# A change to a kernel

A Trainium2 kernel in raw Bass. Each change is traced through the code before it is run; then its result is given, and at the end why.

## The inputs

From the reference program:

~~~python
D_MODEL = 1024
BATCH = 1
SEQ = 1024
DEPTH = 1
CHUNK = 64
D_MIX = D_MODEL
RWKV_HEADS = 8
RWKV_HEAD_DIM = 64
RWKV_WIDTH = RWKV_HEADS * RWKV_HEAD_DIM
DECAY_RANK = 64
A_RANK = 64
GATE_RANK = 128
GN_EPS = 64e-5
ATTN_HEADS = 8
ATTN_HEAD_DIM = 64
ATTN_WIDTH = ATTN_HEADS * ATTN_HEAD_DIM
IDX_HEADS = 8
IDX_DIM = 64
MAX_TOPK = 256
Q_BLOCK = 64
REL_BUCKETS = 32
REL_MAX_DISTANCE = 128
D_FF = 4 * D_MODEL
PLE_DIM = 256
NORM_EPS = 1e-6
LN_EPS = 1e-6
NEG_INF = -1e30
RWKV_SPLITS = (RWKV_WIDTH, DECAY_RANK, RWKV_WIDTH, RWKV_WIDTH, A_RANK, GATE_RANK)
RWKV_COLS = sum(RWKV_SPLITS)
DSA_SPLITS = (ATTN_WIDTH, ATTN_WIDTH, ATTN_WIDTH, IDX_HEADS * IDX_DIM, IDX_DIM, IDX_HEADS)
DSA_COLS = sum(DSA_SPLITS)
IN_COLS = RWKV_COLS + DSA_COLS
kernel_name = 'hybrid_rwkv7_dsa_stream_block'
_drawn_inputs = setup_inputs
def setup_inputs(seed: int = 0) -> dict:
    key = jax.random.key(seed)
    ks = iter(jax.random.split(key, 32))
    nrm = lambda shape, s: jax.random.normal(next(ks), shape, jnp.float32) * s
    gain = lambda shape: 1.0 + nrm(shape, 0.05)
    H, N = RWKV_HEADS, RWKV_HEAD_DIM
    return {
        'x': nrm((BATCH, SEQ, D_MODEL), 1.0),
        'p': nrm((DEPTH, BATCH, SEQ, PLE_DIM), 1.0),
        'w_in': nrm((DEPTH, D_MODEL, IN_COLS), D_MODEL ** -0.5),
        'shift_mu': jax.random.uniform(next(ks), (DEPTH, RWKV_COLS), jnp.float32),
        'rwkv_w0': nrm((DEPTH, RWKV_WIDTH), 1.0) - 1.0,
        'rwkv_w2': nrm((DEPTH, DECAY_RANK, RWKV_WIDTH), 0.5 * DECAY_RANK ** -0.5),
        'rwkv_a0': nrm((DEPTH, RWKV_WIDTH), 0.1),
        'rwkv_a2': nrm((DEPTH, A_RANK, RWKV_WIDTH), 0.5 * A_RANK ** -0.5),
        'rwkv_g2': nrm((DEPTH, GATE_RANK, RWKV_WIDTH), GATE_RANK ** -0.5),
        'rwkv_k_k': 0.85 + nrm((DEPTH, RWKV_WIDTH), 0.05),
        'rwkv_k_a': 1.0 + nrm((DEPTH, RWKV_WIDTH), 0.05),
        'rwkv_r_k': nrm((DEPTH, H, N), 0.1),
        'rwkv_ln_g': gain((DEPTH, RWKV_WIDTH)),
        'rwkv_ln_b': nrm((DEPTH, RWKV_WIDTH), 0.02),
        'idx_k_ln_g': gain((DEPTH, IDX_DIM)),
        'idx_k_ln_b': nrm((DEPTH, IDX_DIM), 0.02),
        'rel_bias': nrm((REL_BUCKETS, ATTN_HEADS), 0.5),
        'w_out': nrm((DEPTH, D_MIX, D_MODEL), D_MIX ** -0.5),
        'w_ffn1': nrm((DEPTH, D_MODEL, D_FF), D_MODEL ** -0.5),
        'w_ffn2': nrm((DEPTH, D_FF, D_MODEL), D_FF ** -0.5),
        'w_ple': nrm((DEPTH, PLE_DIM, D_MODEL), PLE_DIM ** -0.5),
        'w_ple_gate': nrm((DEPTH, D_MODEL, D_MODEL), D_MODEL ** -0.5),
        'norm_mix_pre': gain((DEPTH, D_MODEL)),
        'norm_mix_post': gain((DEPTH, D_MODEL)),
        'norm_ffn_pre': gain((DEPTH, D_MODEL)),
        'norm_ffn_post': gain((DEPTH, D_MODEL)),
        'norm_ple_pre': gain((DEPTH, D_MODEL)),
        'norm_ple_post': gain((DEPTH, D_MODEL)),
    }
def setup_inputs(seed=0):
    import zlib
    import numpy as np
    out = dict(_drawn_inputs(seed))
    spreads = {}
    factors = {'rwkv_k_k': 19.687,
     'rwkv_ln_b': 4.167,
     'idx_k_ln_g': 2.935,
     'idx_k_ln_b': 19.26,
     'norm_ple_pre': 5.697}
    for name, (base, spread) in spreads.items():
        noise = np.random.default_rng([zlib.crc32(name.encode()), seed]).standard_normal(out[name].shape)
        drawn = base * np.exp(spread * noise) if base else spread * noise
        out[name] = __import__('jax').numpy.asarray(drawn.astype(out[name].dtype))
    for name, factor in factors.items():
        out[name] = (out[name] * factor).astype(out[name].dtype)
    return out
~~~

## The kernel

This version passes the check below. Parts that the changes do not touch are left out, as marked.

~~~python
from contextlib import ExitStack
import numpy as np
import concourse.bass as bass
from concourse import mybir
from concourse.alu_op_type import AluOpType as ALU
F32 = mybir.dt.float32
F32R = mybir.dt.float32r
U32 = mybir.dt.uint32
I32 = mybir.dt.int32
ACT = mybir.ActivationFunctionType
P = 128
SEQ = 1024
D = 1024
KB = D // P
HALF = 512
# ... lines 16 to 18 left out
TILES = SEQ // P
CHUNK = 64
HEADS = 8
PAIRS = HEADS // 2
N = 64
# ... lines 24 to 35 left out
LEVELS = (1, 2, 4, 8, 16, 32)
# ... lines 37 to 47 left out
class Scope(ExitStack):
# ... lines 49 to 57 left out
    def pb(self, name, shape, dtype):
        return self.enter_context(self.nc.psum_tensor(f"{name}_{self.tag}", shape, dtype))
# ... lines 60 to 113 left out
class Norm:
    QS = HALF // P
    def __init__(self, nc, ctx, name, src, gain, common, by_block=False, added=False):
# ... lines 117 to 132 left out
    def square(self, act, n):
# ... lines 134 to 142 left out
        act.activation(to, self.src[:, k, h * HALF:(h + 1) * HALF], ACT.Square).then_inc(self.squared, 1)
# ... lines 144 to 153 left out
        last = max(n for n in range(NH * KB) if self.step(n)[0] == h)
# ... lines 155 to 165 left out
    def take_root(self, act, h):
        act.wait_ge(self.summed, h + 1 if self.added is not None else (h + 1) * KB)
# ... lines 168 to 185 left out
def norms(nc, common, x, y=None, post=None, pre=None, hi=None, lo=None, load=None, w=None, tiles=None,
          summed_y=None):
    STEPS = NH * KB
    blocks = [(n, n % KB, slice(n // KB * HALF, (n // KB + 1) * HALF)) for n in range(STEPS)]
    with Scope(nc) as ctx:
# ... lines 191 to 193 left out
        loaded = [ctx.sem(f"x_loaded{k}") for k in range(KB)] if load is not None else None
# ... lines 195 to 219 left out
        def _(act):
# ... lines 221 to 229 left out
            if pre is not None:
# ... lines 231 to 240 left out
                for m, k, cut in blocks:
# ... lines 242 to 244 left out
                    act.activation(hi[:, k, cut], out_x[:, m % 4, :], ACT.Copy).then_inc(rounded, 1)
        @block.tensor
        def _(pe):
            for norm in ([ny] if y is not None else []) + ([nx] if pre is not None else []):
                if norm.added is not None:
                    for h in range(NH):
                        if norm is not summed_y:
# ... lines 252 to 259 left out
            if w is not None:
                w.credit_multiplied(pe)
        @block.vector
        def _(dve):
            def add(n):
                m, k, cut = blocks[n]
                dve.wait_ge(ny.scaled, m + 1)
                dve.tensor_tensor(x[:, k, cut], x[:, k, cut], out_y[:, m % 4, :], ALU.add).then_inc(ready[0], 1)
            def remainder(n):
                m, k, cut = blocks[n]
                dve.wait_ge(rounded, m + 1)
                dve.tensor_tensor(lo[:, k, cut], out_x[:, m % 4, :], hi[:, k, cut].bitcast(F32), ALU.subtract).then_inc(written[0], 1)
            if y is not None:
                if summed_y is None:
# ... lines 274 to 281 left out
            if pre is not None:
                if nx.added is not None:
# ... lines 284 to 293 left out
        def _(pool):
            if y is not None:
                for n in range(1, STEPS, 2):
                    m, k, cut = blocks[n]
                    pool.wait_ge(ny.scaled, m + 1)
                    pool.tensor_tensor(x[:, k, cut], x[:, k, cut], out_y[:, m % 4, :], ALU.add).then_inc(ready[1], 1)
            if pre is not None:
                if w is not None:
                    w.start_remainders(pool)
                for n in range(1, STEPS, 2):
                    m, k, cut = blocks[n]
                    pool.wait_ge(rounded, m + 1)
                    pool.tensor_tensor(lo[:, k, cut], out_x[:, m % 4, :], hi[:, k, cut].bitcast(F32), ALU.subtract).then_inc(written[1], 1)
class Weights:
# ... lines 308 to 318 left out
    def start_rounding(self, act):
        for u in range(2):
            act.wait_ge(self.loaded[u], 16)
            act.activation(self.hi[u][:, :], self.raw[:, u, :], ACT.Copy).then_inc(self.rounded, 1)
# ... lines 323 to 333 left out
    def round(self, act, j, i, u):
        act.wait_ge(self.loaded[u], i * 16 + 16)
        act.wait_ge(self.multiplied, j + 1)
        act.activation(self.hi[u][:, :], self.raw[:, u, :], ACT.Copy).then_inc(self.rounded, 1)
# ... lines 338 to 340 left out
def dense_block(pe, acc, w, u, hi, lo, k, kblocks, width, m):
    col = slice(k * width + m * P, k * width + (m + 1) * P)
    for h in range(NH):
        cut = slice(h * HALF, (h + 1) * HALF)
        pe.matmul(acc[:, cut], w.hi[u][:, col], hi[:, k, cut], start=(k == 0), stop=False)
        pe.matmul(acc[:, cut], w.hi[u][:, col], lo[:, k, cut], start=False, stop=False)
        last = pe.matmul(acc[:, cut], w.lo[u][:, col], hi[:, k, cut], start=False, stop=(k == kblocks - 1))
    return last
def dense(pe, acc, w, u, hi, lo, kblocks, width, m):
    for h in range(NH):
        cut = slice(h * HALF, (h + 1) * HALF)
# ... lines 352 to 357 left out
class Projection:
    def __init__(self, nc, ctx, io, zT, hi, lo, first, w, own_place=True):
# ... lines 360 to 362 left out
        self.acc = ctx.pb("z_acc", [P, 2, SEQ], F32)
# ... lines 364 to 383 left out
    def copy(self, act, j, i, u):
        act.wait_ge(self.w.multiplied, j + 3)
        act.wait_ge(self.stored[u], i * 16 + 16)
        act.activation(self.z[:, u, :], self.acc[:, u, :], ACT.Copy).then_inc(self.copied, 1)
def ffn(nc, io, hi, lo, total, w):
# ... lines 389 to 391 left out
    with Scope(nc) as ctx:
# ... lines 393 to 396 left out
        acc = ctx.pb("ffn_acc", [P, 2, 2, SEQ], F32)
# ... lines 398 to 454 left out
def project_out(nc, io, sources, hi, lo, out, x, norm):
    with Scope(nc) as ctx:
# ... lines 457 to 459 left out
        acc = ctx.pb("out_acc", [P, 2, SEQ], F32)
# ... lines 461 to 464 left out
        def _(sp):
            for j in range(2):
                w.load(sp, io["w_out"][j], j, j)
            for k, src in enumerate(sources):
# ... lines 469 to 479 left out
        def _(act):
            for k in range(KB):
                act.wait_ge(loaded[k % RAW], 16 * (k // RAW + 1))
                act.activation(hi[:, k, :], raw[:, k % RAW, :], ACT.Copy).then_inc(rounded, 1)
# ... lines 484 to 527 left out
def per_layer(nc, io, hi, lo, out, w, norm):
    PB = PLE // P
    with Scope(nc) as ctx:
# ... lines 531 to 535 left out
        acc = ctx.pb("gate_acc", [P, SEQ], F32)
        acc_p = ctx.pb("p_acc", [P, SEQ], F32)
# ... lines 538 to 547 left out
        def _(act):
            act.wait_ge(rows_loaded, 32)
            for k in range(2 * PB):
                act.activation(rows_hi[:, k, :], raw[:, k, :], ACT.Copy).then_inc(rows_rounded, 1)
# ... lines 552 to 575 left out
        def _(pe):
            for j in range(KB):
# ... lines 578 to 587 left out
                for h in range(NH):
                    cut = slice(h * HALF, (h + 1) * HALF)
# ... lines 590 to 605 left out
A_T, R_T, B_T, K_T, V_T, BONUS, GATE = range(7)
def project_and_prepare(nc, io, zT, hi, lo, out, rw, dec, w):
    HEAD = PAIR_BLK + 3
    COUNT = KI_BLK + 1
    with Scope(nc) as ctx:
# ... lines 611 to 618 left out
        csum, before = ctx.sb("rate_sum", [P, SEQ], F32), ctx.sb("rate_sum_before", [P, SEQ], F32)
        e_c = ctx.sb("exp_c", [P, SEQ], F32)
        e_neg, e_before = rate, before
        kk, sq = ctx.sb("kk", [P, SEQ], F32), ctx.sb("kk_squared", [P, SEQ], F32)
# ... lines 623 to 629 left out
        ps_w, ps_a = [ctx.pb(n, [P, SEQ], F32) for n in ("ps_w_and_g", "ps_a_and_norm")]
# ... lines 631 to 645 left out
        def _(sp):
# ... lines 647 to 650 left out
            def load_parameters(p, e):
                for dst, src in ((pars, "pair"), (w2a2s, "w2a2"), (g2s, "g2")):
                    sp.dma_start(dst[e][:, :], io[src][p]).then_inc(ldp[e], 16)
            load_parameters(0, 0)
            for p, blocks, i, e in steps(sp):
                sp.wait_ge(done, p + 1)
                load_parameters(p + 1, 1 - e)
                for b, (j, _, u) in enumerate(blocks[:3]):
# ... lines 659 to 670 left out
        def _(act):
            def copy(j, b, u):
                act.wait_ge(w.multiplied, j + 3)
                act.activation(z[b][:, 1:SEQ + 1], proj.acc[:, u, :], ACT.Copy).then_inc(proj.copied, 1)
            proj.credit_copied(act)
            for j in range(HEAD):
# ... lines 677 to 681 left out
                if j == PAIR_BLK + 1:
                    act.wait_ge(mixed_wg, 2)
                    act.activation(wa[0:N, :], out[0:N, 0, :], ACT.Tanh).then_inc(acted_wg, 1)
                    act.activation(wa[N:P, :], out[N:P, 0, :], ACT.Copy).then_inc(acted_wg, 1)
                    act.activation(sg[:, :], out[:, 1, :], ACT.Sigmoid).then_inc(acted_wg, 1)
            for p, blocks, _, e in steps(act):
                par = pars[e]
                def copy_next(b):
                    act.wait_ge(zstored[b], p * 16 + 16)
                    copy(blocks[b][0], b, blocks[b][2])
                w.round(act, *blocks[1])
# ... lines 693 to 696 left out
                act.activation(sq[:, :], kk[:, :], ACT.Square).then_inc(squares, 1)
                w.round(act, *blocks[2])
# ... lines 699 to 706 left out
                act.activation(e_before[:, :], before[:, :], ACT.Exp, scale=-KAPPA).then_inc(exped, 1)
                act.wait_ge(low_rank, p * 3 + 3)
                act.wait_ge(stored, p * 112 + 112)
                act.activation(out[:, GATE, :], ps_g[:, :], ACT.Copy).then_inc(copied, 1)
                w.round(act, *blocks[3])
# ... lines 712 to 719 left out
            for j in range(COUNT - 2, COUNT):
                act.wait_ge(w.multiplied, j + 3)
                act.activation(last_places[j % 2][:, :], proj.acc[:, j % 2, :], ACT.Copy).then_inc(proj.copied, 1)
        @block.tensor
        def _(pe):
# ... lines 725 to 728 left out
            def both(ps, lhs, rhs):
                for h in range(NH):
                    cut = slice(h * HALF, (h + 1) * HALF)
                    last = pe.matmul(ps[:, cut], lhs, rhs[:, cut], start=True, stop=True)
                return last
            for p, blocks, i, e in steps(pe):
# ... lines 735 to 740 left out
                proj.multiply(pe, blocks[0][0], blocks[0][2])
# ... lines 742 to 745 left out
                for j, _, u in blocks[1:3]:
# ... lines 747 to 750 left out
        def _(pool):
# ... lines 752 to 755 left out
            for p, blocks, i, e in steps(pool):
                par = pars[e]
                w.remainder(pool, blocks[1][0], blocks[1][2])
                w.remainder(pool, blocks[2][0], blocks[2][2])
# ... lines 760 to 767 left out
                w.remainder(pool, blocks[3][0], blocks[3][2])
            w.remainder(pool, COUNT - 1, (COUNT - 1) % 2)
        @block.vector
        def _(dve):
# ... lines 772 to 789 left out
            for p, _, i, e in steps(dve):
# ... lines 791 to 798 left out
                dve.tensor_scalar(kk[:, :], k[:, :], par[:, K_K:K_K + 1], None, ALU.mult).then_inc(kk_ready, 1)
# ... lines 800 to 810 left out
                link(dve.tensor_scalar(root[:, :], root[:, :], 1e-12, None, ALU.max))
                link(dve.reciprocal(inv[:, :], root[:, :]))
                link(dve.tensor_tensor(kk[:, :], kk[:, :], inv[:, :], ALU.mult))
                link(dve.tensor_tensor(a[:, :], a[:, :], kk[:, :], ALU.mult))
                dve.wait_ge(exped, p * 3 + 3)
# ... lines 816 to 822 stand in the diff
            link.leave(2 * PER, PAIRS // 2)
def need(eng, sem, count):
    if count > 0:
        eng.wait_ge(sem, count)
def rwkv_chunks(nc, io, rw, dec, y):
    LV = len(LEVELS) - 1
    HH = HEADS // 2
    SLOTS = 5
    STEPS = range(-1, TILES + 2)
# ... lines 832 to 837 stand in the diff
        ident = tab[:, CI:CI + P]
        ones2 = tab[:, CB:CB + P]
        causal2 = tab[:, CM:CM + 2 * N].rearrange("p (o t) -> p o t", o=1).broadcast_to([P, HH, 2 * N])
        unit = tab[:, CE:CE + N].rearrange("p (o t) -> p o t", o=1).broadcast_to([P, 2 * HH, N])
        def region(l, x):
            at = tab[:, CP + l * 2 * N:CP + (l + 1) * 2 * N].rearrange("p (x o t) -> p x o t", x=2, o=1)
            return at[:, x, :, :].broadcast_to([P, x.stop - x.start, HH, N]).bitcast(U32)
# ... lines 845 to 851 left out
        tm = rotating("by_time", [P, 4, 2, 2, N])
        mx = rotating("masked_products", [P, HH, 4, N])
        tt = rotating("inverse_and_transpose", [P, 2, HH, N])
        gg = rotating("lower_ak_v", [P, HH, N])
        add = rotating("from_own_chunk", [P, HH, 2 * N])
        xs = per_half("level_product", [P, HH, N])
        wt = per_half("w_transposed", [P, 2, 2, N])
        ur = per_half("u_and_r_state", [P, HH, 2, N])
        state = per_half("state", [P, 2, N])
        kept = per_half("state_decayed", [P, 2, N])
        osb = per_half("o", [P, HH, N])
        st6 = per_half("bn_stats", [P, HH, 6])
        mv = per_half("mean_var", [P, HH, 2])
        std = per_half("std", [P, HH])
        rstd = per_half("rstd", [P, HH])
        on = per_half("o_normed", [P, 2, 2, N])
# ... lines 868 to 875 stand in the diff
            return [ctx.sem(f"{name}{h}") for h in range(2)]
        (turned, by_time, products1, cut1, t0_ready, products2, cut2, unit_set, own_products, own_copied,
         tg_done, tg_copied, wt_done, wt_copied, level_x, level_x_copied, level_sum, level_added,
         ws_done, u_ready, kb_done, state_ready, state_decayed, o2_done, o_ready, stats, rooted, inverted, normed,
         y_turned, y_copied, y_summed, y_gated) = [sems(n) for n in (
            "turned", "by_time", "products1", "cut1", "t0_ready", "products2", "cut2", "unit_set", "own_products", "own_copied",
            "tg_done", "tg_copied", "wt_done", "wt_copied", "level_x", "level_x_copied", "level_sum", "level_added",
# ... lines 883 to 888 left out
        def slots():
            for s in STEPS:
                for n in range(2 * LV):
                    yield s, n, [(0, n, s)] + ([(1, n - 1, s)] if n else [(1, 2 * LV - 1, s - 1)])
        @block.sync
        def _(sp):
# ... lines 895 to 908 left out
                                 yo[h][i % 2][:, :, :]).then_inc(stored[h][i % 2], 16)
                    if i + SLOTS < TILES:
                        load(i + SLOTS, h)
            for h in range(2):
                for u in range(2):
# ... lines 914 to 943 stand in the diff
                    return
                pe.wait_ge(loaded[h][f % SLOTS], 32 * (f // SLOTS + 1))
                need(pe, own_copied[h], 2 * f)
                need(pe, state_ready[h], 4 * upto(s - 1))
                need(pe, o_ready[h], upto(s - 1))
                for x, which in enumerate((A_T, B_T, K_T, V_T)):
                    for q in range(2):
# ... lines 951 to 956 stand in the diff
                    return
# ... lines 958 to 968 stand in the diff
                if f >= TILES:
                    return
                pe.wait_ge(cut1[h], f + 1)
                pe.wait_ge(t0_ready[h], f + 1)
                F = fac[f % SLOTS]
# ... lines 974 to 980 stand in the diff
                if not 0 <= i < TILES:
                    return
                need(pe, cut2[h], upto(s + 2))
                need(pe, state_ready[h], 4 * upto(s - 1))
                need(pe, o_ready[h], upto(s - 1))
                pe.wait_ge(normed[h], 2 * i + 2)
                for q in range(2):
                    pe.transpose(bank[h][:, 0, q * P:(q + 1) * P], on[h][:, q, :, :], ident)
                pe.matmul(bank[h][:, 1, 0:2 * P], ones2, fac[i % SLOTS][:, 2 * h:2 * h + 2, BONUS, :], start=True, stop=True).then_inc(y_turned[h], 1)
            def own_chunk(h, s):
                f, t = s + 1, s - 1
                need(pe, y_copied[h], 3 * upto(s - 1))
# ... lines 993 to 1010 stand in the diff
                if not 0 <= t < TILES:
                    return
                pe.wait_ge(own_copied[h], 2 * upto(s + 2))
# ... lines 1014 to 1021 stand in the diff
                if not 0 <= t < TILES:
                    return
                pe.wait_ge(wt_copied[h], t + 1)
                if t == 0 and j == 0:
                    pe.wait_ge(zeroed, 1)
                need(pe, u_ready[h], 2 * t + j)
                need(pe, state_ready[h], 2 * (2 * t + j))
                for q in range(2):
                    for e, k in enumerate(half):
                        pe.matmul(bank[h][c, e, q * 4 * N:(q * 4 + 1) * N], wt[h][k, j, q, :], state[h][k, q, :], start=True, stop=True)
                    for e, k in enumerate(half):
                        last = pe.matmul(bank[h][c, e, (q * 4 + 1) * N:(q * 4 + 2) * N], fac[t % SLOTS][k, 2 * h + q, R_T, c], state[h][k, q, :], start=True, stop=True)
                last.then_inc(ws_done[h], 1)
            def into_state(h, s, j):
                t, c = s - 1, half[j]
# ... lines 1037 to 1039 left out
                for q in range(2):
                    for e, k in enumerate(half):
                        pe.matmul(bank[h][k, 0, q * N:(q + 1) * N], tm[h][t % 3][c, TK, q, e, :], tm[h][t % 3][c, TV, q, e, :], start=True, stop=False)
                    for e, k in enumerate(half):
                        last = pe.matmul(bank[h][k, 0, q * N:(q + 1) * N], tm[h][t % 3][c, TB, q, e, :], ur[h][c, 2 * e + q, 0, :], start=False, stop=True)
                last.then_inc(kb_done[h], 1)
                if j == 1:
                    for hd in range(HH):
                        for c in half:
                            last = pe.matmul(bank[h][c, 1, hd * N:(hd + 1) * N], mx[h][t % 3][c, hd, BR, :], ur[h][c, hd, 0, :], start=True, stop=True)
# ... lines 1050 to 1060 stand in the diff
                    elif k == 1:
                        multiply_b(h, at)
                    elif k == 2:
                        multiply_k(h, at)
                    elif k == 3:
                        turn_y(h, at)
                    elif k == 4:
                        own_chunk(h, at)
                    elif k == 5:
                        turn_w(h, at)
                    elif k in (6, 8):
                        from_state(h, at, k // 8)
                    else:
                        into_state(h, at, k // 9)
        @block.scalar
        def _(act):
            def copy_x(h, s, l):
# ... lines 1078 to 1090 stand in the diff
                        if f < TILES:
                            act.wait_ge(turned[h], f + 1)
                            need(act, kb_done[h], 2 * (f - 2))
                            act.activation(tm[h][f % 3][:, :, :, :, :], bank[h][:, :, :], ACT.Copy).then_inc(by_time[h], 1)
                        if 0 <= i < TILES:
                            act.wait_ge(stats[h], 8 * i + 8)
                            act.activation(std[h][:, :], mv[h][:, :, 1], ACT.Sqrt, bias=gn_eps[:, 0:1]).then_inc(rooted[h], 1)
                        if f < TILES:
                            need(act, wt_done[h], f - 2)
                            act.activation(tt[h][f % 3][:, :, :, :], unit, ACT.Copy).then_inc(unit_set[h], 1)
                    elif k == 4:
# ... lines 1102 to 1114 stand in the diff
                            act.activation(wt[h][:, :, :, :], bank[h][:, :, 0:2 * N], ACT.Copy).then_inc(wt_copied[h], 1)
        @block.gpsimd
        def _(pool):
            for h in range(2):
                last = pool.memset(state[h][:, :, :], 0.0)
            last.then_inc(zeroed, 1)
            pool.memset(gn_eps[:, :], GN_EPS).then_inc(eps_set, 1)
            pool.wait_ge(zeroed, 1)
            for s, n, pieces in slots():
                for h, k, at in pieces:
# ... lines 1125 to 1127 left out
                    if k == 1 and 0 <= i < TILES:
                        pool.wait_ge(inverted[h], i + 1)
                        need(pool, y_turned[h], i)
# ... lines 1131 to 1133 left out
                    elif k == 4 and 0 <= i < TILES:
# ... lines 1135 to 1137 left out
                        need(pool, stored[h][i % 2], 16 * (i // 2))
                        pool.tensor_tensor(yo[h][i % 2][:, :, :], ysum[h][:, :, :], fac[i % SLOTS][:, 2 * h:2 * h + 2, GATE, :], ALU.mult).then_inc(y_gated[h], 1)
                    elif k in (6, 8) and 0 <= t < TILES:
                        n = 2 * t + k // 8
                        need(pool, state_ready[h], 2 * n)
                        pool.tensor_tensor(kept[h][:, :, :], state[h][:, :, :], dec[:, 2 * h:2 * h + 2, n:n + 1].broadcast_to([P, 2, N]), ALU.mult).then_inc(state_decayed[h], 1)
        @block.vector
        def _(dve):
            def add_level(h, s, l):
                if not 0 <= s < TILES:
# ... lines 1148 to 1159 stand in the diff
                        if f < TILES:
                            dve.wait_ge(products1[h], f + 1)
                            need(dve, o2_done[h], f - 2)
# ... lines 1163 to 1169 stand in the diff
                    elif k == 2:
                        if f < TILES:
                            dve.wait_ge(products2[h], f + 1)
                            dve.tensor_tensor(mx[h][f % 3][:, :, KA:KR + 1, :].rearrange("p h x t -> p h (x t)"), by_head[h][:, :, 0:2 * N], causal2, ALU.mult).then_inc(cut2[h], 1)
                    elif k == 3:
                        if 0 <= i < TILES:
                            dve.wait_ge(y_turned[h], i + 1)
                            need(dve, y_gated[h], i)
                            for q in range(2):
                                p = 2 * h + q
                                dve.tensor_scalar(ysum[h][:, q, :], bank[h][:, 0, q * P:(q + 1) * P], ln[:, p, 0:1], ln[:, p, 1:2], ALU.mult, ALU.add).then_inc(y_copied[h], 1)
                            dve.tensor_tensor(bonus[h][:, :, :], bank[h][:, 1, 0:2 * P].rearrange("p (q t) -> p q t", q=2), fac[i % SLOTS][:, 2 * h:2 * h + 2, V_T, :], ALU.mult).then_inc(y_copied[h], 1)
                    elif k in (6, 8):
                        if 0 <= t < TILES:
                            j, c = k // 8, half[k // 8]
                            dve.wait_ge(ws_done[h], 2 * t + j + 1)
                            dve.wait_ge(tg_copied[h], t + 1)
                            dve.wait_ge(own_copied[h], 2 * t + 2)
                            need(dve, o2_done[h], t)
                            dve.tensor_tensor(ur[h][c, :, :, :].rearrange("p h x v -> p h (x v)"), by_head[h][c, :, 0:2 * N], add[h][t % 3][c, :, :], ALU.add).then_inc(u_ready[h], 1)
                    elif k in (7, 9):
                        if 0 <= t < TILES:
# ... lines 1192 to 1194 left out
                            for q in range(2):
                                p = 2 * h + q
                                dve.scalar_tensor_tensor(state[h][:, q, :], bank[h][:, 0, q * N:(q + 1) * N], dec[:, p, n:n + 1], kept[h][:, q, :], ALU.mult, ALU.add).then_inc(state_ready[h], 1)
                            if k == 9:
                                dve.wait_ge(o2_done[h], t + 1)
                                need(dve, normed[h], 2 * t)
                                dve.tensor_tensor(osb[h][:, :, :], bank[h][:, 1, 0:HH * N].rearrange("p (h v) -> p h v", h=HH), ur[h][:, :, 1, :], ALU.add).then_inc(o_ready[h], 1)
                                dve.wait_ge(o_ready[h], t + 1)
                                for hd in range(HH):
                                    dve.bn_stats(st6[h][:, hd, :], osb[h][:, hd, :]).then_inc(stats[h], 1)
                                dve.wait_ge(stats[h], 8 * t + 4)
                                for hd in range(HH):
                                    dve.bn_aggr(mv[h][:, hd, :], st6[h][:, hd, :]).then_inc(stats[h], 1)
def index_prepare(nc, io, zT, kiT, wi):
    with Scope(nc) as ctx:
# ... lines 1210 to 1217 left out
        ps_k = ctx.pb("ps_key", [P, TILES, P], F32)
# ... lines 1219 to 1262 left out
def index_scores(nc, io, zT, kiT, wi, score, causal):
    tiles = list(range(FIRST, TILES))
    with Scope(nc) as ctx:
        qi = ctx.sb("index_queries", [P, 2, PAIRS, P], F32)
        rl = ctx.sb("index_relu", [P, 2, SEQ], F32)
        ps = ctx.pb("ps_index", [P, 2, SEQ], F32)
# ... lines 1269 to 1272 left out
        def _(sp):
            sp.dma_start(causal[:, :], io["causal"]).then_inc(cl, 16)
            for j, t in enumerate(tiles):
# ... lines 1276 to 1279 left out
        def _(pe):
            for j, t in enumerate(tiles):
                keys = (t + 1) * P
                pe.wait_ge(loaded[j % 2], 16 * (j // 2 + 1))
                for h in range(HEADS):
# ... lines 1285 to 1287 left out
                    for c in range(0, keys, HALF):
                        cut = slice(c, min(c + HALF, keys))
# ... lines 1290 to 1292 left out
        def _(act):
            for j, t in enumerate(tiles):
# ... lines 1295 to 1302 left out
        def _(dve):
            link = Link(dve, own)
            for j, t in enumerate(tiles):
# ... lines 1306 to 1318 left out
def project_and_select(nc, io, zT, hi, lo, score, mask, causal, va, near):
    tiles = list(range(FIRST, TILES))
    T = len(tiles)
    COUNT = ZBLKS - AV_BLK
    with Scope(nc) as ctx:
# ... lines 1324 to 1327 left out
        count, kept, need = [ctx.sb(n, [P, T], F32) for n in ("count", "count_of_best", "need")]
# ... lines 1329 to 1337 left out
        ps_b = ctx.pb("ps_bias", [P, 2, HALF], F32)
        ps_v = ctx.pb("ps_values", [P, SEQ], F32)
# ... lines 1340 to 1345 left out
        both = slice(shared[0] - FIRST, shared[1] - FIRST + 1)
# ... lines 1347 to 1375 left out
        def _(act):
# ... lines 1377 to 1389 left out
            for h in range(HEADS):
                act.wait_ge(biased, h + 1)
                act.activation(vec[:, h, :], ps_b[:, h % 2, 0:BVEC], ACT.Copy).then_inc(bias_copied, 1)
            for p in range(PAIRS):
                act.wait_ge(v_done, p + 1)
                act.activation(va[:, :, p, :], ps_v[:, :].rearrange("s (t f) -> s t f", t=TILES), ACT.Copy).then_inc(v_copied, 1)
            for j, t in enumerate(tiles):
                act.wait_ge(summed, j + 1)
                act.activation(mask[t][:, :], above[j % 2][:, 0:(t + 1) * P], ACT.Copy, scale=-NEG, bias=NEG).then_inc(mask_out, 1)
# ... lines 1399 to 1428 left out
        def _(dve):
# ... lines 1430 to 1436 left out
            for j, t in enumerate(tiles):
                link(dve.memset(limit[:, j:j + 1], float(2 * TOPK - (t + 1) * P if t in shared else TOPK)))
            def find_bit(n):
# ... lines 1440 to 1446 left out
                for j, t in enumerate(tiles):
# ... lines 1448 to 1452 left out
                dve.copy_predicated(kept[:, :], reached[:, :].bitcast(U32), count[:, :])
                link(dve.copy_predicated(best[:, :], reached[:, :].bitcast(U32), thr[:, :]))
# ... lines 1455 to 1477 left out
            for j, t in enumerate(tiles):
# ... lines 1479 to 1482 left out
                link(dve.scalar_tensor_tensor(need[:, j:j + 1], rank[:, keys - 1:keys], of_ties[:, j:j + 1], from_kept[:, j:j + 1], ALU.mult, ALU.add))
                link(dve.scalar_tensor_tensor(eq[:, c], rank[:, c], need[:, j:j + 1], eq[:, c], ALU.is_le, ALU.mult))
# ... lines 1485 to 1488 left out
def attend(nc, io, zT, y, mask, va, near):
# ... lines 1490 to 1492 left out
    with Scope(nc) as ctx:
# ... lines 1494 to 1505 left out
        ps_s = [ctx.pb(f"ps_logits{e}", [P, SEQ], F32) for e in range(2)]
        ps_p = ctx.pb("ps_probs_transposed", [P, SEQ], F32)
        ps_o = [ctx.pb(f"ps_o_and_transposed{v}", [P, HALF], F32) for v in range(2)]
# ... lines 1509 to 1543 left out
        def _(pe):
# ... lines 1545 to 1547 left out
            def logits(k):
# ... lines 1549 to 1553 left out
                for c in range(0, keys, HALF):
                    cut = slice(c, min(c + HALF, keys))
# ... lines 1556 to 1577 left out
            for k, (ahead, now, before, past) in steps():
                if past is not None:
                    turn_o(past)
                if ahead is not None:
                    logits(ahead)
                if now is not None:
                    turn(now, 0)
                if before is not None:
                    weigh(before, 1)
                if now is not None:
# ... lines 1588 to 1590 left out
        def _(act):
            def scale(p):
                act.wait_ge(loaded[p % 2], 32 * (p // 2 + 1))
                act.activation(qs[p % 2][:, :], qT[p % 2][:, :], ACT.Copy, scale=N ** -0.5).then_inc(scaled, 1)
            def copy(k, e):
# ... lines 1596 to 1599 left out
                act.activation(ptr[e][:, 0:(t + 1) * P], ps_p[:, 0:(t + 1) * P], ACT.Copy).then_inc(turned_copied, 1)
# ... lines 1601 to 1608 left out
            for k, (ahead, now, before, past) in steps():
                if k % TILES == 0 and k // TILES + 1 < PAIRS:
                    scale(k // TILES + 1)
                for e in range(2):
                    if now is not None:
                        copy(now, e)
                for e in range(2):
                    if ahead is not None:
                        exponentials(ahead, e)
        @block.vector
        def _(dve):
# ... lines 1620 to 1663 left out
            for k, (ahead, now, before, past) in steps():
                if past is not None:
                    copy_y(past)
                if ahead is not None:
# ... lines 1668 to 1671 left out
                if before is not None:
# ... lines 1673 to 1748 left out
def lay_out(inputs):
# ... lines 1750 to 1766 left out
    pair = np.stack(mu_of + [pick("rwkv_" + n) for n in ("w0", "a0", "k_k", "k_a", "r_k")], 2)
# ... lines 1768 to 1805 left out
~~~

## The check

Each version is built for the chip and then run in the instruction-level simulator with its race detector on. The run must end, and the outputs must be finite and agree with the reference within bounds. A version can fail by a data race, a semaphore race, a deadlock, NaN or inf, wrong values, a read of memory that it has not written, or a refusal by the build. The simulator fills memory that was never written with NaN and refuses most reads of bytes that still belong to an earlier tile. The race detector takes semaphore waits and drains, with what follows from them, as order. Queue order serves between TensorE's matmuls and transposes, except in the row-tile case below; on another engine it does not order a compute instruction's write after an earlier compute instruction's read, whatever the distance. It also counts as data races, when nothing orders them, two engines on one PSUM bank and 32-partition quadrant, reads included; two matmuls from different row tiles of one tiling mode into one bank and quadrant; and two Pool instructions in which different Q7 cores both read or both write the same 16 partitions, the cores being counted from each operand's start partition. A wait on an engine's compute instruction covers its earlier compute instructions. Most reads of SBUF or PSUM bytes last written under another tensor's name are refused, padding included.

## Change 1, to the kernel above

~~~diff
--- before.py
+++ after.py
@@ -816,7 +816,9 @@
                 dve.wait_ge(stored, p * 112 + 112)
                 dve.sem_inc(wait_passed, 1)
                 dve.scalar_tensor_tensor(out[:, BONUS, :], r[:, :], par[:, R_K:R_K + 1], k[:, :], ALU.mult, ALU.mult)
-                dve.scalar_tensor_tensor(out[:, A_T, :], kk[:, :], -1.0, e_before[:, :], ALU.mult, ALU.mult)
+                for c in range(2):
+                    by_chunk = lambda x: x.rearrange("p (i c t) -> p i c t", i=TILES, c=2)
+                    dve.scalar_tensor_tensor(by_chunk(out[:, A_T, :])[:, :, 1 - c, :], by_chunk(kk[:, :])[:, :, c, :], -1.0, by_chunk(e_before[:, :])[:, :, c, :], ALU.mult, ALU.mult)
                 dve.tensor_tensor(out[:, R_T, :], r[:, :], e_c[:, :], ALU.mult)
                 dve.tensor_tensor(out[:, B_T, :], a[:, :], e_neg[:, :], ALU.mult)
                 dve.tensor_tensor(out[:, K_T, :], k[:, :], e_neg[:, :], ALU.mult).then_inc(done, 1)
@@ -832,6 +834,7 @@
     BA, BR, KA, KR = range(4)
     TA, TB, TK, TV = range(4)
     half = [slice(c * N, (c + 1) * N) for c in range(2)]
+    over = ((half[0], half[1]), (half[1], half[0]))
     upto = lambda n: min(max(n, 0), TILES)
     with Scope(nc) as ctx:
         tab = ctx.sb("shape_table", [P, CW], F32)
@@ -868,8 +871,7 @@
         ysum = per_half("y_before_gate", [P, 2, P])
         bonus = per_half("bonus_v", [P, 2, P])
         yo = [[ctx.sb(f"y_out{h}{u}", [P, 2, P], F32) for u in range(2)] for h in range(2)]
-        ps_x = [ctx.pb(f"ps_level_x{h}", [P, HALF], F32) for h in range(2)]
-        ps_t = [ctx.pb(f"ps_level_sum{h}", [P, 2, HH, N], F32) for h in range(2)]
+        ps_l = [ctx.pb(f"ps_level{h}", [P, 4, HH, N], F32) for h in range(2)]
         bank = [ctx.pb(f"ps_pieces{h}", [P, 2, HALF], F32) for h in range(2)]
         by_head = [b[:, :, :].rearrange("p e (q w) -> p (e q) w", q=2) for b in bank]
         def sems(name):
@@ -914,30 +916,30 @@
                     sp.wait_ge(stored[h][u], 16 * (TILES // 2))
         @block.tensor
         def _(pe):
-            def take_x(h, s, l):
-                if not 0 <= s < TILES:
-                    return
-                if l == 0:
-                    pe.wait_ge(cut1[h], s + 1)
-                    pe.wait_ge(t0_ready[h], s + 1)
-                else:
-                    pe.wait_ge(level_added[h], LV * s + l)
+            def levels(hx, hs, sx, ss, lx, ls):
+                x, m = 0 <= sx < TILES, 0 <= ss < TILES
+                if x and lx == 0:
+                    pe.wait_ge(cut1[hx], sx + 1)
+                    pe.wait_ge(t0_ready[hx], sx + 1)
+                elif x:
+                    pe.wait_ge(level_added[hx], LV * sx + lx)
+                if m:
+                    pe.wait_ge(level_x_copied[hs], LV * ss + ls + 1)
+                    need(pe, level_added[hs], LV * ss + ls)
                 for hd in range(HH):
-                    for c in half:
-                        last = pe.matmul(ps_x[h][c, hd * N:(hd + 1) * N], mx[h][s % 3][c, hd, BA, :], tt[h][s % 3][c, 0, hd, :], start=True, stop=True)
-                last.then_inc(level_x[h], 1)
-            def take_sum(h, s, l):
-                if not 0 <= s < TILES:
-                    return
-                pe.wait_ge(level_x_copied[h], LV * s + l + 1)
-                need(pe, level_added[h], LV * s + l)
-                for hd in range(HH):
-                    if l < LV - 1:
-                        for c in half:
-                            pe.matmul(ps_t[h][c, 0, hd, :], tt[h][s % 3][c, 1, hd, :], xs[h][c, hd, :], start=True, stop=True)
-                    for c in half:
-                        last = pe.matmul(ps_t[h][c, 1, hd, :], xs[h][c, hd, :], tt[h][s % 3][c, 1, hd, :], start=True, stop=True)
-                last.then_inc(level_sum[h], 1)
+                    if x:
+                        for a, b in over:
+                            last_x = pe.matmul(ps_l[hx][b, 0, hd, :], mx[hx][sx % 3][a, hd, BA, :], tt[hx][sx % 3][a, 0, hd, :], start=True, stop=True)
+                    if m:
+                        for a, b in over:
+                            last_s = pe.matmul(ps_l[hs][b, 2, hd, :], xs[hs][b, hd, :], tt[hs][ss % 3][b, 1, hd, :], start=True, stop=True)
+                        if ls < LV - 1:
+                            for a, b in over:
+                                last_s = pe.matmul(ps_l[hs][a, 1, hd, :], tt[hs][ss % 3][b, 1, hd, :], xs[hs][b, hd, :], start=True, stop=True)
+                if x:
+                    last_x.then_inc(level_x[hx], 1)
+                if m:
+                    last_s.then_inc(level_sum[hs], 1)
             def turn(h, s):
                 f = s + 1
                 if f >= TILES:
@@ -951,6 +953,9 @@
                         at = (x % 2 * 2 + q) * P
                         last = pe.transpose(bank[h][:, x // 2, at:at + P], fac[f % SLOTS][:, 2 * h + q, which, :], ident)
                 last.then_inc(turned[h], 1)
+            def a_and_r(F, c):
+                blocks = F.rearrange("f x (c t) -> f (x c) t", c=2)
+                return blocks[:, 2 * A_T + 1:2 * R_T + 1, :] if c is half[0] else blocks[:, 2 * A_T:2 * R_T + 2:3, :]
             def multiply_b(h, s):
                 f = s + 1
                 if f >= TILES:
@@ -958,11 +963,12 @@
                 pe.wait_ge(by_time[h], f + 1)
                 F = fac[f % SLOTS]
                 for q in range(2):
-                    for c in half:
+                    for c, o in over:
                         for e, k in enumerate(half):
-                            pe.matmul(bank[h][c, e, q * 4 * N:(q * 4 + 1) * N], F[k, 2 * h + q, A_T, c], F[k, 2 * h + q, B_T, c], start=True, stop=True)
+                            pe.matmul(bank[h][c, e, q * 4 * N:(q * 4 + 1) * N], F[k, 2 * h + q, A_T, o], F[k, 2 * h + q, B_T, c], start=True, stop=True)
+                            pe.matmul(bank[h][o, e, (q * 4 + 3) * N:(q * 4 + 4) * N], F[k, 2 * h + q, B_T, c], F[k, 2 * h + q, A_T, o], start=True, stop=True)
                         for e, k in enumerate(half):
-                            last = pe.matmul(bank[h][c, e, (q * 4 + 1) * N:(q * 4 + 3) * N], F[k, 2 * h + q, B_T, c], F[k, 2 * h + q, A_T:R_T + 1, c], start=True, stop=True)
+                            last = pe.matmul(bank[h][c, e, (q * 4 + 1) * N:(q * 4 + 3) * N], F[k, 2 * h + q, B_T, c], a_and_r(F[k, 2 * h + q], c), start=True, stop=True)
                 last.then_inc(products1[h], 1)
             def multiply_k(h, s):
                 f = s + 1
@@ -974,7 +980,7 @@
                 for q in range(2):
                     for c in half:
                         for e, k in enumerate(half):
-                            last = pe.matmul(bank[h][c, e, q * 4 * N:(q * 4 + 2) * N], F[k, 2 * h + q, K_T, c], F[k, 2 * h + q, A_T:R_T + 1, c], start=True, stop=True)
+                            last = pe.matmul(bank[h][c, e, q * 4 * N:(q * 4 + 2) * N], F[k, 2 * h + q, K_T, c], a_and_r(F[k, 2 * h + q], c), start=True, stop=True)
                 last.then_inc(products2[h], 1)
             def turn_y(h, s):
                 i = s - 2
@@ -993,18 +999,19 @@
                 need(pe, cut2[h], upto(s + 2))
                 if f < TILES:
                     pe.wait_ge(by_time[h], f + 1)
-                    for x, which in enumerate((KA, KR)):
-                        for hd in range(HH):
-                            for c in half:
-                                last = pe.matmul(bank[h][c, 0, (2 * hd + x) * N:(2 * hd + x + 1) * N], mx[h][f % 3][c, hd, which, :],
-                                                 tm[h][f % 3][c, TV, hd % 2, hd // 2, :], start=True, stop=True)
+                    for hd in range(HH):
+                        v = tm[h][f % 3][:, TV, hd % 2, hd // 2, :]
+                        for a, b in over:
+                            pe.matmul(bank[h][b, 0, hd * N:(hd + 1) * N], mx[h][f % 3][a, hd, KA, :], v[a], start=True, stop=True)
+                        for c in half:
+                            last = pe.matmul(bank[h][c, 1, hd * N:(hd + 1) * N], mx[h][f % 3][c, hd, KR, :], v[c], start=True, stop=True)
                     last.then_inc(own_products[h], 1)
                 if 0 <= t < TILES:
                     pe.wait_ge(level_added[h], LV * t + LV)
                     pe.wait_ge(own_copied[h], 2 * t + 2)
                     for hd in range(HH):
-                        for c in half:
-                            last = pe.matmul(bank[h][c, 1, hd * N:(hd + 1) * N], tt[h][t % 3][c, 1, hd, :], gg[h][t % 3][c, hd, :], start=True, stop=True)
+                        for a, b in over:
+                            last = pe.matmul(bank[h][a, 0, (HH + hd) * N:(HH + hd + 1) * N], tt[h][t % 3][b, 1, hd, :], gg[h][t % 3][b, hd, :], start=True, stop=True)
                     last.then_inc(tg_done[h], 1)
             def turn_w(h, s):
                 t = s - 1
@@ -1014,8 +1021,8 @@
                 pe.wait_ge(tg_copied[h], t + 1)
                 for q in range(2):
                     for e, k in enumerate(half):
-                        for j, c in enumerate(half):
-                            last = pe.matmul(bank[h][k, j, q * N:(q + 1) * N], tm[h][t % 3][c, TA, q, e, :], tt[h][t % 3][c, 1, 2 * e + q, :], start=True, stop=True)
+                        for j, (a, b) in enumerate(over):
+                            last = pe.matmul(bank[h][k, j, q * N:(q + 1) * N], tm[h][t % 3][b, TA, q, e, :], tt[h][t % 3][b, 1, 2 * e + q, :], start=True, stop=True)
                 last.then_inc(wt_done[h], 1)
             def from_state(h, s, j):
                 t, c = s - 1, half[j]
@@ -1050,11 +1057,10 @@
                     last.then_inc(o2_done[h], 1)
             pe.wait_ge(tab_ld, 32)
             for s, n, pieces in slots():
-                for h in range(2):
-                    if n % 2 == 0:
-                        take_x(h, s, n // 2)
-                    else:
-                        take_sum(h, s, n // 2)
+                if n % 2 == 0:
+                    levels(0, 1, s, s if n else s - 1, n // 2, n // 2 - 1 if n else LV - 1)
+                else:
+                    levels(1, 0, s, s, n // 2, n // 2)
                 for h, k, at in pieces:
                     if k == 0:
                         turn(h, at)
@@ -1078,13 +1084,11 @@
                 if not 0 <= s < TILES:
                     return
                 act.wait_ge(level_x[h], LV * s + l + 1)
-                act.activation(xs[h][:, :, :], ps_x[h][:, 0:HH * N], ACT.Copy).then_inc(level_x_copied[h], 1)
+                act.activation(xs[h][:, :, :], ps_l[h][:, 0, :, :], ACT.Copy).then_inc(level_x_copied[h], 1)
             act.wait_ge(tab_ld, 32)
             act.wait_ge(eps_set, 1)
             for s, n, pieces in slots():
-                if n % 2 == 0:
-                    for h in range(2):
-                        copy_x(h, s, n // 2)
+                copy_x(n % 2, s, n // 2)
                 for h, k, at in pieces:
                     f, t, i = at + 1, at - 1, at - 2
                     if k == 0:
@@ -1102,13 +1106,13 @@
                         if f < TILES:
                             act.wait_ge(own_products[h], f + 1)
                             need(act, tg_done[h], f - 2)
-                            pair = bank[h][:, 0, :].rearrange("p (h w) -> p h w", h=HH)
-                            act.activation(gg[h][f % 3][:, :, :], pair[:, :, 0:N], ACT.Copy).then_inc(own_copied[h], 1)
+                            pair = bank[h][:, :, :].rearrange("p b (x h w) -> p b x h w", x=2, h=HH)
+                            act.activation(gg[h][f % 3][:, :, :], pair[:, 0, 0, :, :], ACT.Copy).then_inc(own_copied[h], 1)
                             need(act, u_ready[h], 2 * (f - 2))
-                            act.activation(add[h][f % 3][:, :, N:2 * N], pair[:, :, N:2 * N], ACT.Copy).then_inc(own_copied[h], 1)
+                            act.activation(add[h][f % 3][:, :, N:2 * N], pair[:, 1, 0, :, :], ACT.Copy).then_inc(own_copied[h], 1)
                         if 0 <= t < TILES:
                             act.wait_ge(tg_done[h], t + 1)
-                            act.activation(add[h][t % 3][:, :, 0:N], bank[h][:, 1, 0:HH * N].rearrange("p (h w) -> p h w", h=HH), ACT.Copy).then_inc(tg_copied[h], 1)
+                            act.activation(add[h][t % 3][:, :, 0:N], bank[h][:, 0, HH * N:].rearrange("p (h w) -> p h w", h=HH), ACT.Copy).then_inc(tg_copied[h], 1)
                     elif k == 5:
                         if 0 <= t < TILES:
                             act.wait_ge(wt_done[h], t + 1)
@@ -1148,12 +1152,15 @@
                     return
                 x = slice(0, 2) if l < LV - 1 else slice(1, 2)
                 dve.wait_ge(level_sum[h], LV * s + l + 1)
-                dve.copy_predicated(tt[h][s % 3][:, x, :, :], region(l + 1, x), ps_t[h][:, x, :, :]).then_inc(level_added[h], 1)
+                dve.copy_predicated(tt[h][s % 3][:, x, :, :], region(l + 1, x), ps_l[h][:, 1 + x.start:1 + x.stop, :, :]).then_inc(level_added[h], 1)
             dve.wait_ge(tab_ld, 32)
             for s, n, pieces in slots():
                 if n % 2:
-                    for h in range(2):
-                        add_level(h, s, n // 2)
+                    add_level(0, s, n // 2)
+                elif n:
+                    add_level(1, s, n // 2 - 1)
+                else:
+                    add_level(1, s - 1, LV - 1)
                 for h, k, at in pieces:
                     f, t, i = at + 1, at - 1, at - 2
                     if k == 1:
@@ -1163,7 +1170,7 @@
                             dve.tensor_tensor(mx[h][f % 3][:, :, BA:BR + 1, :].rearrange("p h x t -> p h (x t)"), by_head[h][:, :, N:3 * N], causal2, ALU.mult).then_inc(cut1[h], 1)
                             dve.wait_ge(unit_set[h], f + 1)
                             dve.copy_predicated(tt[h][f % 3][:, :, :, :], region(0, slice(0, 2)),
-                                                by_head[h][:, :, 0:2 * N].rearrange("p h (x t) -> p x h t", x=2)).then_inc(t0_ready[h], 1)
+                                                by_head[h].rearrange("p h (x t) -> p x h t", x=4)[:, 0:4:3, :, :]).then_inc(t0_ready[h], 1)
                         if 0 <= i < TILES:
                             dve.wait_ge(rooted[h], i + 1)
                             dve.reciprocal(rstd[h][:, :], std[h][:, :]).then_inc(inverted[h], 1)
~~~

### Trace

1. The hunks, in order.
   - `project_and_prepare`: `out[:, A_T, :]` is written by two DVE instructions, with the two 64-column chunks of each tile swapped.
   - `over` is added: pairs (half0, half1) and (half1, half0).
   - PSUM: `ps_x` and `ps_t` become `ps_l[h]`, [P, 4, 4, 64].
   - `take_x`/`take_sum` become `levels`, which staggers the two h.
   - `a_and_r` is new; `multiply_b` also writes slot 3; `multiply_k` has a new moving operand.
   - `own_chunk` has new banks and halves; `turn_w` reads half b.
   - The main loop, `copy_x`, the ACT copies for k == 4, `add_level`, and the `t0_ready` `copy_predicated` source follow.

2. The A_T write. For c = 0 it reads chunk 0 of `kk` and `e_before` and writes columns 64 to 127 of each tile; c = 1 fills columns 0 to 63. All 1024 columns are written, on SBUF, with an immediate scalar. `done` rides on the later K_T instruction of the same queue and covers both. Closed.

3. PSUM space. `ps_l[h]` holds 4·4·64 = 1024 fp32, two banks: indices 0 and 1 in the first, 2 and 3 in the second. Two h take four banks; the removed tensors took one each, four in all. `bank` takes the other four. Eight banks, unchanged.

4. `a_and_r`. The blocks of `F` are A: 0, 1 and R: 2, 3. For half0 the slice is 1:3, A chunk 0 (swapped into block 1) and R chunk 0. For half1 it is 0:4:3, blocks 0 and 3, A chunk 1 and R chunk 1. `over` and `half` hold the same slice objects, so `c is half[0]` holds. Values are right.

5. `multiply_b`. Per head 256 columns: slot 0 is A'B at half c, slots 1 and 2 are B'A and B'R at half c, slot 3 is B'A at half o. Bank e is written only from row half k, so no bank and quadrant sees two row tiles. All four slots of both halves are filled before `products1`. The predicated copy takes slots 0 and 3 with `[:, 0:4:3, :, :]`, so `tt[.., 0]` of chunk a sits in half a and `tt[.., 1]` in half b. `multiply_k` waits `cut1` and `t0_ready` before overwriting. The mask rows come from a table whose layout is left out; whether both halves repeat cannot be seen.

6. `levels`, geometry. X: row a, out half b, index 0. Sum at index 2: row b, out half b, other bank. Sum at index 1: row b, out half a. In the first bank half1 is always written from row half0, and half0 from row half1, for indices 0 and 1 alike. The second bank pairs half b with row b. `hx` and `hs` always differ. No row-tile conflict. Chunk a's X sits in half b, beside its `tt[.., 1]`, so the products match.

7. `levels`, order, LV = 5. Slot 0 runs x(0, s, 0) and sum(1, s-1, 4); slot 1 runs x(1, s, 0) and sum(0, s, 0); slot 9 runs x(1, s, 4) and sum(0, s, 4). ACT `copy_x(n % 2, s, n // 2)` and the DVE `add_level` branches give the same sequence, and step s = 8 slot 0 still serves tile 7 of h = 1. Does x write index 0 while DVE reads index 1 in the same bank? For `lx > 0` the wait on `level_added` covers that read. For `lx == 0` the last add reads only index 2, in the other bank, and the fourth add was awaited by PE before the last sum. ACT's read of index 0 is covered by `level_x_copied` before the sum. `xs` is rewritten only after `level_x`, which follows the older sum on the PE queue. Closed.

8. `own_chunk`, values. KA products go to bank 0, columns 0 to 255, out half b; KR goes to bank 1, columns 0 to 255, half c. `tg` goes to bank 0, columns 256 to 511, row b, out half a. Row pairing in bank 0 is the same for KA and `tg`. `gg` of chunk a sits in half b with `tt[b, 1]`, and `add` reads the right slices. `turn_w` writes bank j from row b only, and `tm[b, TA]` follows the swapped A. Values close.

9. `own_chunk`, order. Formerly KA and KR lay in bank 0 and `tg` in bank 1, so `tg` could be written while ACT emptied bank 0. Now `tg` shares bank 0 with KA. Does PE wait for ACT's KA read before `tg`? The lines between are `last.then_inc(own_products[h], 1)`, `pe.wait_ge(level_added[h], LV * t + LV)` and `pe.wait_ge(own_copied[h], 2 * t + 2)`.
   - s = 1: f = 2, t = 0. PE writes KA and KR of tile 2 and `own_products` reaches 3. The next waits are `level_added` ≥ 5 and `own_copied` ≥ 2.
   - `own_copied` stood at 4 once tiles 0 and 1 were copied; the copy of tile 2 into `gg` makes it 5. The wait for 2 is already met.
   - ACT, on `own_products` ≥ 3, runs `act.activation(gg[h][f % 3][:, :, :], pair[:, 0, 0, :, :], ACT.Copy)`, a read of bank 0 over all partitions.
   - PE meanwhile writes `bank[h][a, 0, (HH + hd) * N:(HH + hd + 1) * N]` in that bank, both halves.

10. Could another wait order the two? `level_added` for tile 0 comes from DVE reading level sums and follows nothing of ACT's copy of tile 2. ACT's `need(act, tg_done[h], f - 2)` is 0 at f = 2, and generally names the `tg` of the step before, so it does not hold the copy until after this `tg`. The wait for all copies, `pe.wait_ge(own_copied[h], 2 * upto(s + 2))`, stands in `turn_w`, after `tg`. At s = 0 there is no `tg`; a middle step, s = 4, has f = 5, t = 3, wait ≥ 8 against a needed 11, already at 10; s = 6, the last with both parts, waits ≥ 12 against 15. Every step from 1 to 6, for both h, is unordered.

11. The Trainium skill's PSUM page says that a TensorE write and a ScalarE read on one bank and 32-partition quadrant collide even at disjoint columns, so separate columns do not help. The check counts that as a data race.

12. Weighing. The layout, the staggering and the operands hold; the unseen mask table is only a possible trouble. The collision in bank 0 between the `tg` matmuls and the `gg` copy follows from the printed waits on every schedule, first at s = 1. The forecast is a data race in the form of a PSUM bank conflict.

Verdict before the run: it fails with a data race (chance of passing: 4 in 100).

### Result

The version failed with a data race.

~~~text
PsumBankConflict: PSUM bank conflict (core 0): Activation READ(ps_pieces0_13) and the earlier PE WRITE(ps_pieces0_13) both use PSUM bank 4, partitions 0-31, and nothing orders them: the earlier instruction is PE instruction #3025 and engine Activation is only synchronized with PE instructions through #3018.
Prior Instruction I-6659 :  PE Matmult out=[dt.float32@ps_pieces0_13_set+448:[[1024, 64], [1, 64]]] in=[dt.float32@lower_ak_v00_13_set+16576:[[256, 64], [1, 64]], dt.float32@inverse_and_transpose00_13_set+33216:[[512, 64], [1, 64]]] start_tensor_calc=True stop_tensor_calc=True tile_size=(64, 64) tile_position=(64, 0) 
Current Instruction I-10277 : ACT Activation wait:S[own_products0_13]>=3 out=[dt.float32@lower_ak_v02_13_set:[[256, 128], [1, 256]]] in=[dt.float32@ps_pieces0_13_set:[[1024, 128], [1, 256]], 0, 1, 0] func=ActivationFunctionType.Copy  update:S[own_copied0_13]++1
~~~

## Trying a fix

Steps 9 and 10 found this fault. Activation I-10277, waiting on `own_products0_13` >= 3, reads `ps_pieces0_13` in bank 4; Prior I-6659, PE instruction #3025, is the `tg` matmul into column 448, beyond #3018. The `tg` matmuls need a wait counting tile `f`'s `gg` copy.

~~~diff
--- before.py
+++ after.py
@@ -1009,5 +1009,5 @@
                 if 0 <= t < TILES:
                     pe.wait_ge(level_added[h], LV * t + LV)
-                    pe.wait_ge(own_copied[h], 2 * t + 2)
+                    pe.wait_ge(own_copied[h], min(2 * f + 1, 2 * TILES))
                     for hd in range(HH):
                         for a, b in over:
~~~

`own_copied` rises twice per tile, `gg` first, so 2 * f + 1 orders `tg` after the bank 0 read; the bank 1 read may continue. The count exceeds the old 2 * t + 2, and the cap of 16 serves the last steps. The new risk is a deadlock, but the `gg` copy needs only this step's products and the previous step's `tg_done`. The unseen mask table and another hidden conflict remain smaller risks. Chance of passing: 88 in 100.

The patched version passed the check.

The run confirms that the added order removes the conflict, that it does not deadlock, and that the mask table fits; the patched version was not run on a chip. The patch cures the fault, giving up the overlap of `tg` with the `gg` copy. "exceeds the old 2 * t + 2" fails at s = 8: both are 16. "needs only" leaves out the waits ahead of that copy in ACT's queue.

## Why change 1 failed

The deciding rule is on the Trainium skill's PSUM page and in the check: a TensorE write against a ScalarE read on one bank and quadrant collides, disjoint columns included.

In the passing kernel KA and KR were in bank 0 and `tg` in bank 1, so the banks differed. The old count of `own_copied` therefore never had to cover the current tile's copy.

A chip can raise `PSUM_COLLISION` and return wrong reads (not run).

The trace in hindsight. The forecast before the first run was right. Steps 9 and 10 decided it: at s = 1 the wait is already met, and no other wait holds `tg` behind the `gg` copy. Step 11 supplied the bank rule.

Recounted: waits 8 against 11 at s = 4, 12 against 15 at s = 6, steps 1 to 6, and eight PSUM banks all hold.

Step 5 left the mask table open, its lines being left out. The patched version keeps the same layout and masks and passed, so in the simulator that doubt is settled.

To carry over. When a change moves a matmul result into the PSUM bank of another result that a different engine is still emptying, check that some wait orders the new write against that read on the bank and quadrant, and compute whether the existing wait's count is already met by earlier tiles.
